# A change to a kernel

A Trainium2 kernel in Tile. Each change is traced through the code before it is run; then its result is given, and at the end why.

## The inputs

From the reference program:

~~~python
D_MODEL = 1024
BATCH = 1
SEQ = 512
DEPTH = 1
D_MIX = D_MODEL
MLSTM_WIDTH = D_MIX // 2
MLSTM_HEADS = 4
MLSTM_HEAD_DIM = MLSTM_WIDTH // MLSTM_HEADS
MLSTM_CHUNK = 64
CONV_WIDTH = 4
POOL_WIDTH = D_MIX - MLSTM_WIDTH
POOL_WINDOWS = (2, 4, 8, 16)
POOL_GROUPS = len(POOL_WINDOWS)
POOL_GROUP_DIM = POOL_WIDTH // POOL_GROUPS
N_IN = 4 * MLSTM_WIDTH + 2 * MLSTM_HEADS + POOL_WIDTH
N_EXPERTS = 32
TOP_K = 4
D_FF = D_MODEL
SWIGLU_LIMIT = 7.0
SWIGLU_ALPHA = 1.702
EXPERT_BLOCK = 128
EPS = 1e-5
kernel_name = "hybrid_mlstm_pool_moe_block"
_drawn_inputs = setup_inputs
def setup_inputs(seed: int = 0) -> dict:
    key = jax.random.key(seed)
    ks = jax.random.split(key, 20)
    f32 = jnp.float32
    L_, D, E, F, H = DEPTH, D_MODEL, N_EXPERTS, D_FF, MLSTM_HEADS
    nrm = lambda k, shape, s: jax.random.normal(k, shape, f32) * s
    x = jax.random.normal(ks[0], (BATCH, SEQ, D), f32)
    norm1_g = 1.0 + nrm(ks[1], (L_, D), 0.02)
    w_in = nrm(ks[2], (L_, D, N_IN), D ** -0.5)
    ig_b = nrm(ks[3], (L_, H), 0.1)
    fg_b = jnp.broadcast_to(jnp.linspace(3.0, 6.0, H, dtype=f32), (L_, H)) + nrm(ks[4], (L_, H), 0.1)
    conv_w = nrm(ks[5], (L_, CONV_WIDTH, 2 * MLSTM_WIDTH), CONV_WIDTH ** -0.5)
    head_norm_g = 1.0 + nrm(ks[6], (L_, MLSTM_WIDTH), 0.02)
    pool_w = nrm(ks[7], (L_, POOL_GROUPS, POOL_GROUP_DIM, POOL_GROUP_DIM), POOL_GROUP_DIM ** -0.5)
    pool_scale = 1.0 + nrm(ks[8], (L_, POOL_WIDTH), 0.02)
    w_out = nrm(ks[9], (L_, D_MIX, D), D_MIX ** -0.5)
    norm2_g = 1.0 + nrm(ks[10], (L_, D), 0.02)
    w_router = nrm(ks[11], (L_, D, E), D ** -0.5)
    b_router = nrm(ks[12], (L_, E), 0.01)
    w_gate = nrm(ks[13], (L_, E, D, F), D ** -0.5)
    b_gate = nrm(ks[14], (L_, E, F), 0.01)
    w_up = nrm(ks[15], (L_, E, D, F), D ** -0.5)
    b_up = nrm(ks[16], (L_, E, F), 0.01)
    w_down = nrm(ks[17], (L_, E, F, D), F ** -0.5)
    b_down = nrm(ks[18], (L_, E, D), 0.01)
    normf_g = 1.0 + nrm(ks[19], (D,), 0.02)
    return {"x": x, "norm1_g": norm1_g, "w_in": w_in, "ig_b": ig_b, "fg_b": fg_b,
            "conv_w": conv_w, "head_norm_g": head_norm_g, "pool_w": pool_w,
            "pool_scale": pool_scale, "w_out": w_out, "norm2_g": norm2_g,
            "w_router": w_router, "b_router": b_router, "w_gate": w_gate,
            "b_gate": b_gate, "w_up": w_up, "b_up": b_up, "w_down": w_down,
            "b_down": b_down, "normf_g": normf_g}
def setup_inputs(seed=0):
    import zlib
    import numpy as np
    out = dict(_drawn_inputs(seed))
    spreads = {}
    factors = {'ig_b': 64.0,
     'head_norm_g': 2.67,
     'b_router': 2.748,
     'b_gate': 25.351,
     'b_up': 26.509,
     'b_down': 24.212,
     'normf_g': 22.781,
     'pool_scale': 2.836}
    for name, (base, spread) in spreads.items():
        noise = np.random.default_rng([zlib.crc32(name.encode()), seed]).standard_normal(out[name].shape)
        drawn = base * np.exp(spread * noise) if base else spread * noise
        out[name] = __import__('jax').numpy.asarray(drawn.astype(out[name].dtype))
    for name, factor in factors.items():
        out[name] = (out[name] * factor).astype(out[name].dtype)
    return out
~~~

## The kernel

This version passes the check below. Parts that the changes do not touch are left out, as marked.

~~~python
from contextlib import ExitStack
import concourse.bass as bass
import concourse.tile as tile
from concourse import mybir
from concourse.masks import make_identity
from concourse._compat import with_exitstack
F32 = mybir.dt.float32
FR = mybir.dt.float32r
BF = mybir.dt.bfloat16
I32 = mybir.dt.int32
U32 = mybir.dt.uint32
AF = mybir.ActivationFunctionType
OP = mybir.AluOpType
AX = mybir.AxisListType
PSUM = bass.MemoryType.PSUM
DRAM = bass.MemoryType.DRAM
S, D = 512, 1024
NT = S // 128
NK = D // 128
H, DH = 4, 128
NE = 32
WINDOWS = (2, 4, 8, 16)
EPS = 1e-5
LIMIT = 7.0
ALPHA = 1.702
NB = 4
BIG = 1048576.0
RING = (2, 2, 2)
DBG = {}
@with_exitstack
def tile_block(ctx, tc, x, norm1_g, w_in, ig_b, fg_b, conv_w, head_norm_g, pool_w, pool_scale,
               w_out, norm2_g, w_router, b_router, w_gate, b_gate, w_up, b_up, w_down, b_down,
               normf_g, out):
    nc = tc.nc
    pe, act, dve, gp, sp = nc.tensor, nc.scalar, nc.vector, nc.gpsimd, nc.sync
    def dump(name, ap):
        if name in DBG:
            sp.dma_start(DBG[name], ap)
    const = ctx.enter_context(tc.tile_pool(name="const", bufs=1))
    dram = ctx.enter_context(tc.tile_pool(name="dram", bufs=1, space=DRAM))
    h2d = dram.tile([S * 4, 256], F32, name="h2d")
    yd = dram.tile([S * 4 * 4, 256], F32, name="yd")
    md = dram.tile([H, S], F32, name="md")
    ident = const.tile([128, 128], F32, name="ident")
    make_identity(nc, ident)
    ones_bf = const.tile([128, 128], BF, name="ones_bf")
    gp.memset(ones_bf, 1.0)
    upper = const.tile([128, 128], BF, name="upper")
    gp.affine_select(upper, ones_bf, pattern=[[1, 128]], compare_op=OP.is_gt, fill=0.0, base=0,
                     channel_multiplier=-1)
    iota_i = const.tile([128, 128], I32, name="iota_i")
    iota_e = const.tile([128, NE], F32, name="iota_e")
    gp.iota(iota_i[:, :NE], pattern=[[1, NE]], base=0, channel_multiplier=0)
    gp.tensor_copy(iota_e, iota_i[:, :NE])
    iota_i2 = const.tile([128, 128], I32, name="iota_i2")
    iota_s = const.tile([128, 128], F32, name="iota_s")
    gp.iota(iota_i2, pattern=[[0, 4], [1, 32]], base=0, channel_multiplier=0)
    gp.tensor_copy(iota_s, iota_i2)
    iota_i3 = const.tile([128, 128], I32, name="iota_i3")
    iota_eb = const.tile([128, 128], F32, name="iota_eb")
    gp.iota(iota_i3, pattern=[[16, 32], [1, 4]], base=0, channel_multiplier=0)
    gp.tensor_copy(iota_eb, iota_i3)
    pidx = const.tile([128, 2], I32, name="pidx")
    pcol = const.tile([128, 2], F32, name="pcol")
    gp.iota(pidx[:, 0:1], pattern=[[0, 1]], base=4, channel_multiplier=4)
    gp.iota(pidx[:, 1:2], pattern=[[0, 1]], base=0, channel_multiplier=1)
    jm4_i = const.tile([128, 1], I32, name="jm4_i")
    dve.tensor_scalar(jm4_i, pidx[:, 1:2], 5, None, op0=OP.arith_shift_right)
    gp.tensor_copy(pcol[:, 0:1], pidx[:, 0:1])
    jm4 = const.tile([128, 1], F32, name="jm4")
    dve.tensor_scalar(jm4, jm4_i, -4.0, None, op0=OP.add)
    p4 = pcol[:, 0:1]
    gates_k = const.tile([128, NT, 4], F32, name="gates_k")
    v8 = const.tile([128, NT, 8], F32, name="v8")
    masks = const.tile([128, NT, NE], BF, name="masks")
    ebk = const.tile([128, NT, 4], F32, name="ebk")
    ohs = const.tile([128, NT, 4, 128], BF, name="ohs")
    gi = const.tile([128, NE * NB], I32, name="gi")
    si = const.tile([128, NE * NB], I32, name="si")
    cnt = const.tile([1, NE + 1], I32, name="cnt")
    nhalf = const.tile([128, 4], F32, name="nhalf")
    gp.memset(nhalf, -0.5)
    def rstd_of(pool, src, junk):
        ssq = pool.tile([128, 1], F32, name="ssq", tag="ssq", bufs=4)
        act.activation(junk, src, AF.Square, accum_out=ssq)
        r = pool.tile([128, 1], F32, name="rs", tag="rs", bufs=4)
        gp.tensor_scalar(r, ssq, 1.0 / D, EPS, op0=OP.mult, op1=OP.add)
        gp.tensor_tensor(r, r, nhalf[:, 0:1], op=OP.pow)
        return r
# ... lines 90 to 97 left out
    def load_chunks(n):
        for _ in range(n):
            i = state[0]
            if i == len(chunks):
                return
            state[0] += 1
            kind, e, j = key = chunks[i]
            pool, tag = slots[i % len(slots)]
            w = W[key] = pool.tile([128, 4, D], F32, name=tag, tag=tag, bufs=1)
            if kind == "gu":
                for half in range(2):
                    sp.dma_start(w[:, 2 * half:2 * half + 2], wsrc[half][e, :, 2 * j:2 * j + 2, :])
            else:
                for half in range(2):
                    c = 4 * j + 2 * half
                    sp.dma_start(w[:, 2 * half:2 * half + 2], wsrc[2][e, :, c:c + 2, :])
    def open_pool(name, side):
        return ctx.enter_context(tc.tile_pool(name=name, bufs=1, side=side))
    def open_ring(n, side=None):
        pool = open_pool(f"ring{len(slots)}", side)
        slots.extend((pool, f"wr{len(slots) + i}") for i in range(n))
# ... lines 119 to 127 left out
def mixer(tc, nc, ctx, g):
    pe, act, dve, gp, sp = nc.tensor, nc.scalar, nc.vector, nc.gpsimd, nc.sync
    const, ident, dump, rstd_of, x, md = (g[k] for k in ("const", "ident", "dump", "rstd_of", "x", "md"))
    w_in, w_out = g["w_in"], g["w_out"]
    with ExitStack() as cx:
        pp = cx.enter_context(tc.tile_pool(name="mxp", bufs=1, space=PSUM))
        wp = cx.enter_context(tc.tile_pool(name="wp", bufs=1))
        ci = ExitStack()
        mx = ci.enter_context(tc.tile_pool(name="mx", bufs=1))
        ip = ci.enter_context(tc.tile_pool(name="ip", bufs=1))
        cv = ExitStack()
        av = cv.enter_context(tc.tile_pool(name="av", bufs=1))
        def bank(tag, bufs):
            return pp.tile([128, 512], F32, name=tag, tag=tag, bufs=bufs)
        hhi = ip.tile([128, NK, S], FR, name="hhi")
        hlo = ip.tile([128, NK, S], FR, name="hlo")
        def piece(src):
            raw = wp.tile([128, D], F32, name="wraw", tag="wraw", bufs=4)
            k = src.shape[1]
            rv = raw.rearrange("p (k n) -> p k n", k=k)
            sp.dma_start(rv, src)
            return rv
        def split(rv):
            k = rv.shape[1]
            hi = wp.tile([128, D], FR, name="whi", tag="whi", bufs=4)
            lo = wp.tile([128, D], FR, name="wlo", tag="wlo", bufs=4)
            h3, l3 = (z.rearrange("p (k n) -> p k n", k=k) for z in (hi, lo))
            act.activation(h3, rv, AF.Copy)
            dve.tensor_tensor(l3, rv, h3.bitcast(F32), op=OP.subtract)
            return h3, l3
        def rows_piece(col, i):
            return piece(w_in[0, i * 256:(i + 1) * 256, col:col + 512].rearrange("(k p) n -> p k n", p=128))
        def cols_piece(col):
            return piece(w_in[0, :, col:col + 128].rearrange("(k p) n -> p k n", p=128))
        vs = av.tile([128, NT, H, 130], F32, name="vs")
        n1 = tc.tile_pool(name="n1", bufs=1)
        np_ = n1.__enter__()
        xt = [np_.tile([128, D], F32, name=f"x{t}") for t in range(NT)]
        ldx = lambda t: sp.dma_start(xt[t], x[0, t * 128:(t + 1) * 128, :])
        ldx(0)
        g1b = np_.tile([128, D], F32, name="g1b")
# ... lines 169 to 175 left out
        prow = av.tile([128, 128], F32, name="prow")
# ... lines 177 to 179 left out
        igb = mx.tile([H, 2], F32, name="igb")
        act.dma_start(igb[:, 0:1], g["ig_b"].rearrange("l h -> h l"))
        act.dma_start(igb[:, 1:2], g["fg_b"].rearrange("l h -> h l"))
        wg_raw = av.tile([128, NK, 8], F32, name="wg_raw")
        act.dma_start(wg_raw, w_in[0, :, 2048:2056].rearrange("(k p) n -> p k n", p=128))
        hng = mx.tile([128, 512], F32, name="hng")
        act.dma_start(hng, g["head_norm_g"][0].partition_broadcast(128))
        plw = mx.tile([128, 4, 128], F32, name="plw")
        act.dma_start(plw, g["pool_w"][0].rearrange("g c d -> c g d"))
        gp.memset(vs[:, :, :, 128:130], 1.0)
        wg = av.tile([128, NK, 128], FR, name="wg")
        gp.memset(wg.bitcast(F32), 0.0)
        hm = mx.tile([128, NT, 512], F32, name="hm")
        cT = mx.tile([128, NT, 36], F32, name="cT")
        pcols = mx.tile([128, 36], F32, name="pcols")
        for t in range(NT):
            junk = np_.tile([128, D], F32, name="junk", tag="junk", bufs=1)
# ... lines 197 to 209 left out
        def moving(ws, t, ps):
            sl = slice(t * 128, (t + 1) * 128)
            for k in range(NK):
                hi, lo = ws[k // 2]
                pe.matmul(ps, hhi[:, k, sl], hi[:, k % 2, :], start=(k == 0), stop=False)
                pe.matmul(ps, hhi[:, k, sl], lo[:, k % 2, :], start=False, stop=False)
                pe.matmul(ps, hlo[:, k, sl], hi[:, k % 2, :], start=False, stop=(k == NK - 1))
        def stationary(w, ps):
            hi, lo = w
            for k in range(NK):
                pe.matmul(ps, hi[:, k, :], hhi[:, k, :], start=(k == 0), stop=False)
                pe.matmul(ps, hi[:, k, :], hlo[:, k, :], start=False, stop=False)
                pe.matmul(ps, lo[:, k, :], hhi[:, k, :], start=False, stop=(k == NK - 1))
# ... lines 223 to 234 left out
        ps = bank("acc", 3)
# ... lines 236 to 239 left out
        with tc.tile_pool(name="gp", bufs=1) as gpool:
            gt = gpool.tile([H, 7, S], F32, name="gt")
# ... lines 242 to 257 left out
            cm = gpool.tile([36, S], F32, name="cm")
# ... lines 259 to 271 left out
        at = at_ctx.enter_context(tc.tile_pool(name="at", bufs=1))
        offs = [0, 512, 896, 1152]
        def conv(ps, half, h):
            cw = lambda tap: pcols[:, tap * 8 + half * 4 + h:tap * 8 + half * 4 + h + 1]
            buf = at.tile([128, 4 + S], F32, name="cbuf", tag="cbuf", bufs=2)
            gp.memset(buf[:, 0:4], 0.0)
            act.activation(buf[:, 4:], ps, AF.Copy)
            a = at.tile([128, S], F32, name="ca", tag="ca", bufs=2)
# ... lines 280 to 282 left out
            sg = at.tile([128, S], F32, name=f"qk{half}", tag=f"qk{half}", bufs=2)
# ... lines 284 to 289 left out
        def head(h):
            mb = at.tile([128, S], F32, name="mb", tag="mb", bufs=2)
# ... lines 292 to 299 left out
            P = at.tile([128, 1280], F32, name="P", tag="P", bufs=2)
            for j in range(NT):
# ... lines 302 to 304 left out
                w = at.tile([128, S], F32, name="w", tag="w", bufs=2)
# ... lines 306 to 309 left out
            st = at.tile([128, NT, 6], F32, name="st", tag="st", bufs=2)
            mv = at.tile([128, NT, 2], F32, name="mv", tag="mv", bufs=2)
            den = at.tile([128, NT], F32, name="den", tag="den", bufs=2)
# ... lines 313 to 326 left out
            r = at.tile([128, NT], F32, name="rr", tag="rr", bufs=2)
            sc = at.tile([128, NT], F32, name="sc", tag="sc", bufs=2)
            nb = at.tile([128, NT], F32, name="nb", tag="nb", bufs=2)
# ... lines 330 to 348 left out
        xs = g["xs"] = g["open_pool"]("x1", "right").tile([128, NT, D], F32, name="xs")
# ... lines 350 to 352 left out
        yhi = yp.tile([128, NK, S], FR, name="yhi")
        ylo = yp.tile([128, NK, S], FR, name="ylo")
        wos = [split(rows_piece(1536, i)) for i in range(4)]
        po_ctx = ExitStack()
        po = po_ctx.enter_context(tc.tile_pool(name="po", bufs=1))
        for t in range(NT):
# ... lines 359 to 361 left out
            og = po.tile([128, 512], F32, name="og", tag="og", bufs=2)
# ... lines 363 to 370 left out
        rc = mx.tile([128, 16], F32, name="rc")
        rci = mx.tile([128, 16], I32, name="rci")
        gp.iota(rci, pattern=[[1, 16]], base=1, channel_multiplier=0)
        gp.tensor_copy(rc, rci)
        dve.reciprocal(rc, rc)
        for gi_ in (3, 2, 1, 0):
# ... lines 377 to 380 left out
            up = po.tile([128, 16 + S], F32, name="up", tag="up", bufs=2)
# ... lines 382 to 385 left out
            while sh < wn:
                nx = po.tile([128, 16 + S], F32, name="pw", tag="pw", bufs=2)
# ... lines 388 to 392 left out
            pl = po.tile([128, S], F32, name="pl", tag="pl", bufs=2)
            dve.scalar_tensor_tensor(pl, s[:, 16:], 1.0 / wn, up[:, 16:], op0=OP.mult, op1=OP.subtract)
            e = po.tile([128, 16], F32, name="pe_", tag="pe_", bufs=2)
# ... lines 396 to 408 left out
        with tc.tile_pool(name="op", bufs=1) as op:
            rp = op
            g2b = rp.tile([128, D], F32, name="g2b")
            act.dma_start(g2b, g["norm2_g"][0].partition_broadcast(128))
            brb = rp.tile([128, NE], F32, name="brb")
            act.dma_start(brb, g["b_router"][0].partition_broadcast(128))
            wr = rp.tile([128, NK, NE], F32, name="wr")
            wrv = g["w_router"][0].rearrange("(j i h c) e -> c i j h e", j=4, h=2, c=4)
            for c in range(4):
                for h in range(2):
                    act.dma_start(wr.rearrange("p (j h) e -> p j h e", h=2)[c * 32:(c + 1) * 32, :, h, :], wrv[c, :, :, h, :])
            xs = g["xs"]
            masks, v8, ebk, ohs = (g[k] for k in ("masks", "v8", "ebk", "ohs"))
            upper, ones_bf, iota_e, iota_s, iota_eb, p4, jm4 = (
                g[k] for k in ("upper", "ones_bf", "iota_e", "iota_s", "iota_eb", "p4", "jm4"))
            lists = bank("ms", 2)
            def route(t):
                n = rp.tile([128, D], F32, name="n2", tag="n2", bufs=2)
                r = rstd_of(rp, xs[:, t, :], n)
                act.activation(n, xs[:, t, :], AF.Copy, scale=r)
                h2 = rp.tile([128, 4, 8, 32], F32, name="h2", tag="h2", bufs=2)
                dve.tensor_tensor(h2.rearrange("p j c i -> p j i c"), n.rearrange("p (j i c) -> p j i c", j=4, c=8),
                                  g2b.rearrange("p (j i c) -> p j i c", j=4, c=8), op=OP.mult)
                act.dma_start(g["h2d"][t * 512:(t + 1) * 512, :].rearrange("(p j) w -> p (j w)", j=4),
                              h2.rearrange("p j c i -> p (j c i)"))
                hT = rp.tile([128, NK, 128], F32, name="hT", tag="hT", bufs=2)
                for half in range(2):
                    ps = bank("tr", 2)
                    for kk in range(4):
                        k = half * 4 + kk
                        pe.transpose(ps[:, kk * 128:(kk + 1) * 128],
                                     h2.rearrange("p j c i -> p (j c i)")[:, k * 128:(k + 1) * 128], ident)
                    act.activation(hT[:, half * 4:half * 4 + 4, :], ps.rearrange("p (k s) -> p k s", k=4), AF.Copy)
                ps = bank("ms", 2)
                for k in range(NK):
                    pe.matmul(ps[:, :NE], hT[:, k, :], wr[:, k, :], start=(k == 0), stop=(k == NK - 1))
                lg = rp.tile([128, NE], F32, name="lg", tag="lg", bufs=2)
                dve.tensor_tensor(lg, ps[:, :NE], brb, op=OP.add)
                i8 = rp.tile([128, 8], U32, name="i8", tag="i8", bufs=2)
                dve.max(v8[:, t, :], lg)
                dve.max_index(i8, v8[:, t, :], lg)
                xf = rp.tile([128, 4], F32, name="xf", tag="xf", bufs=2)
                dve.tensor_copy(xf, i8[:, 0:4])
                oh = rp.tile([128, 4, NE], F32, name="oh", tag="oh", bufs=2)
                dve.tensor_tensor(oh, iota_e[:, None, :].to_broadcast([128, 4, NE]),
                                  xf[:, :, None].to_broadcast([128, 4, NE]), op=OP.is_equal)
                with nc.allow_low_precision("counts of 0 and 1"):
                    dve.tensor_reduce(masks[:, t, :], oh.rearrange("p k e -> p e k"), axis=AX.X, op=OP.add)
                ps2 = bank("ms", 2)
                pe.matmul(ps2[:, :NE], upper, masks[:, t, :], start=True, stop=(t == 0))
                for tb in range(t):
                    pe.matmul(ps2[:, :NE], ones_bf, masks[:, tb, :], start=False, stop=(tb == t - 1))
                dve.tensor_tensor(oh, oh, ps2[:, None, :NE].to_broadcast([128, 4, NE]), op=OP.mult)
                rk = rp.tile([128, 4], F32, name="rk", tag="rk", bufs=2)
                dve.tensor_reduce(rk, oh, axis=AX.X, op=OP.add)
                bi = rp.tile([128, 4], I32, name="bi", tag="bi", bufs=2)
                dve.tensor_copy(bi, rk)
                dve.tensor_scalar(bi, bi, 5, None, op0=OP.arith_shift_right)
                dve.scalar_tensor_tensor(ebk[:, t, :], xf, 16.0, bi, op0=OP.mult, op1=OP.add)
                sf = rp.tile([128, 4], F32, name="sf", tag="sf", bufs=2)
                dve.scalar_tensor_tensor(sf, bi, -32.0, rk, op0=OP.mult, op1=OP.add)
                rh = rp.tile([128, 4, 256], BF, name="rh", tag="rh", bufs=2)
                for k in range(4):
                    dve.tensor_scalar(ohs[:, t, k, :], iota_s, sf[:, k:k + 1], None, op0=OP.is_equal)
                    eb = ebk[:, t, k:k + 1]
                    dve.tensor_scalar(rh[:, k, 0:128], iota_eb, eb, p4, op0=OP.is_equal, op1=OP.mult)
                    dve.tensor_scalar(rh[:, k, 128:256], iota_eb, eb, 512.0 * (t + 4 * k), op0=OP.is_equal, op1=OP.mult)
                    pe.matmul(lists[:, :256], ohs[:, t, k, :], rh[:, k, :], start=(t == 0 and k == 0),
                              stop=(t == NT - 1 and k == 3))
            def finish_lists():
                gi, si, cnt = g["gi"], g["si"], g["cnt"]
                pc = bank("ms", 2)
                for t in range(NT):
                    pe.matmul(pc[0:1, :NE], ones_bf[:, 0:1], masks[:, t, :], start=(t == 0), stop=(t == NT - 1))
                dve.tensor_copy(cnt[:, :NE], pc[0:1, :NE])
                dve.tensor_reduce(cnt[:, NE:NE + 1], pc[0:1, :NE], axis=AX.X, op=OP.max)
                ga = rp.tile([128, 128], F32, name="ga")
                vi = rp.tile([128, 128], I32, name="vi")
                dve.tensor_scalar(ga, lists[:, :128], 0.0, BIG, op0=OP.is_equal, op1=OP.mult)
                dve.scalar_tensor_tensor(ga, lists[:, :128], jm4, ga, op0=OP.add, op1=OP.add)
                dve.tensor_copy(vi, lists[:, 128:256])
                dve.tensor_tensor(si, ga, lists[:, 128:256], op=OP.add)
                dve.tensor_scalar(vi, vi, 2047, None, op0=OP.bitwise_and)
                dve.tensor_tensor(gi, ga, vi, op=OP.add)
            for tp in range(2):
                ps = [[bank("acc", 3), bank("acc", 3)], [bank("acc", 3), bank("sc", 1)]]
                for k in range(NK):
# ... lines 496 to 498 left out
                    for tt in range(2):
                        t = tp * 2 + tt
                        sl = slice(t * 128, (t + 1) * 128)
                        for nh in range(2):
                            cs = slice(nh * 512, (nh + 1) * 512)
                            pe.matmul(ps[tt][nh], yhi[:, k, sl], whi[:, cs], start=(i == 0), stop=False)
                            pe.matmul(ps[tt][nh], yhi[:, k, sl], wlo[:, cs], start=False, stop=False)
                            pe.matmul(ps[tt][nh], ylo[:, k, sl], whi[:, cs], start=False, stop=(i == NK - 1))
                for tt in range(2):
                    t = tp * 2 + tt
                    for nh in range(2):
                        cs = slice(nh * 512, (nh + 1) * 512)
                        dve.tensor_tensor(xs[:, t, cs], xs[:, t, cs], ps[tt][nh], op=OP.add)
                    route(t)
            dump("x1", xs)
            finish_lists()
def moe(tc, nc, ctx, g):
    pe, act, dve, gp, sp = nc.tensor, nc.scalar, nc.vector, nc.gpsimd, nc.sync
    const, ident, xs, dump = (g[k] for k in ("const", "ident", "xs", "dump"))
    gi, si, cnt, h2d, yd, out = (g[k] for k in ("gi", "si", "cnt", "h2d", "yd", "out"))
    W, load_chunks = g["W"], g["load_chunks"]
    with tc.tile_pool(name="mo", bufs=1) as mo, tc.tile_pool(name="mop", bufs=1, space=PSUM) as pp:
        bgu_all = mo.tile([128, 512], F32, name="bgu_all")
        bd_all = mo.tile([128, 256], F32, name="bd_all")
# ... lines 523 to 525 left out
        xg = [[mo.tile([128, 256], F32, name=f"xg{u}{b}") for b in range(NB)] for u in range(2)]
        for u in range(2):
            for b in range(NB):
                gp.memset(xg[u][b], 0.0)
        gub = [pp.tile([128, 512], F32, name=f"gub{b}") for b in range(NB)]
        db = [pp.tile([128, 512], F32, name=f"db{b}") for b in range(2)]
        for ps in (gub[2], gub[3], db[0], db[1]):
            dve.memset(ps, 0.0)
        XT, AT, BT, CT, GR = {}, {}, {}, {}, {}
        scat = []
        def gather_block(e, b):
            gp.indirect_dma_start(out=xg[e % 2][b], out_offset=None, in_=h2d,
                                  in_offset=bass.IndirectOffsetOnAxis(ap=gi[:, e * NB + b:e * NB + b + 1], axis=0),
                                  bounds_check=S * 4 - 1, oob_is_err=False)
        def gather(e):
            gather_block(e, 0)
            gather_block(e, 1)
            CT[e] = mo.tile([1, 1], I32, name="ce", tag="ce", bufs=4)
            dve.tensor_copy(CT[e], cnt[0:1, e:e + 1])
            GR[e] = gp.value_load(CT[e], min_val=0, max_val=S)
            with tc.If(GR[e] > 64):
                gather_block(e, 2)
                with tc.If(GR[e] > 96):
                    gather_block(e, 3)
        def xpose(e):
            XT[e] = []
            for b in range(NB):
                t = mo.tile([128, 256], F32, name=f"xt{b}", tag=f"xt{b}", bufs=2)
                dve.transpose(t, xg[e % 2][b])
                XT[e].append(t)
        def bias(e):
            ps = pp.tile([128, 512], F32, name="bps", tag="bps", bufs=1)
            ps2 = pp.tile([128, 256], F32, name="bps2", tag="bps2", bufs=1)
            for dst, src in ((ps, bgu_all), (ps2, bd_all)):
                for q in range(4):
                    pe.matmul(dst[q * 32:(q + 1) * 32, :], ident[:, 4 * e + q:4 * e + q + 1].to_broadcast([128, 32]),
                              src, start=True, stop=True)
            bt = mo.tile([128, 512], F32, name="bgt", tag="bgt", bufs=2)
            bd = mo.tile([128, 256], F32, name="bdt", tag="bdt", bufs=2)
            act.activation(bt, ps, AF.Copy)
            act.activation(bd, ps2, AF.Copy)
            BT[e] = (bt, bd)
        def gu_mm(e, blocks):
            for c in range(8):
                w = W["gu", e, c // 2].rearrange("p (g c) f -> p g c f", g=2)
                for b in blocks:
                    for q in range(4):
                        pe.matmul(gub[b][q * 32:(q + 1) * 32, :], XT[e][b][:, c * 32:(c + 1) * 32],
                                  w[:, :, c % 2, q * 256:(q + 1) * 256], start=(c == 0), stop=(c == 7))
        def act_block(e, b):
            bt = BT[e][0]
            t = mo.tile([128, 512], F32, name="t", tag="t", bufs=2)
            dve.tensor_tensor(t, gub[b], bt, op=OP.add)
            sg = mo.tile([128, 256], F32, name="sg", tag="sg", bufs=2)
            at = mo.tile([128, 256], F32, name=f"at{b}", tag=f"at{b}", bufs=2)
            swiglu(act, dve, t, sg, at)
            AT[e].append(at)
        def d_mm(e, blocks):
            for c in range(8):
                w = W["d", e, c // 4]
                for b in blocks:
                    for q in range(4):
                        pe.matmul(db[b % 2][q * 32:(q + 1) * 32, (b // 2) * 256:(b // 2 + 1) * 256],
                                  AT[e][b][:, c * 32:(c + 1) * 32], w[:, c % 4, q * 256:(q + 1) * 256],
                                  start=(c == 0), stop=(c == 7))
        def y_block(e, b):
            y = mo.tile([128, 256], F32, name="y", tag="y", bufs=6)
            dve.tensor_tensor(y, db[b % 2][:, (b // 2) * 256:(b // 2 + 1) * 256], BT[e][1], op=OP.add)
            return y
        def scatter_block(e, b, y):
            i = gp.indirect_dma_start(out=yd, out_offset=bass.IndirectOffsetOnAxis(
                ap=si[:, e * NB + b:e * NB + b + 1], axis=0), in_=y, in_offset=None,
                bounds_check=S * 16 - 1, oob_is_err=False)
            for o in scat:
                tc.declare_no_dep(i.ins, o.ins, reason="rows of other assignments")
            scat.append(i)
        CR = {}
        gather(0)
        xpose(0)
        for e in range(NE + 1):
            if e < NE:
                bias(e)
                CR[e] = pe.value_load(CT[e], min_val=0, max_val=S)
                if e + 1 < NE:
# ... lines 610 to 613 left out
                    with tc.If(CR[e] > 96):
                        gu_mm(e, (3,))
                load_chunks(4)
                if e + 1 < NE:
                    xpose(e + 1)
                AT[e] = []
                for b in range(NB):
                    act_block(e, b)
            if e > 0:
# ... lines 623 to 628 left out
                load_chunks(2)
                ys = [y_block(d, b) for b in range(NB)]
                scatter_block(d, 0, ys[0])
                scatter_block(d, 1, ys[1])
# ... lines 633 to 635 left out
                        scatter_block(d, 3, ys[3])
def overflow(tc, nc, ctx, g):
    pe, act, dve, gp, sp = nc.tensor, nc.scalar, nc.vector, nc.gpsimd, nc.sync
    cnt, h2d, yd, ohs, ebk, p4, jm4 = (g[k] for k in ("cnt", "h2d", "yd", "ohs", "ebk", "p4", "jm4"))
    wg, wu, wd = (g[k][0].rearrange("e (p c) f -> p e c f", c=8) for k in ("w_gate", "w_up", "w_down"))
    most = nc.values_load(cnt[0:1, NE:NE + 1], min_val=0, max_val=S)
    with tc.If(most > 32 * NB):
        with tc.tile_pool(name="ov", bufs=1) as ov, tc.tile_pool(name="ovp", bufs=1, space=PSUM) as pp:
            nblk = ov.tile([1, NE], I32, name="nblk")
            dve.tensor_scalar(nblk, cnt[:, :NE], 31.0, None, op0=OP.add)
            dve.tensor_scalar(nblk, nblk, 5, None, op0=OP.arith_shift_right)
            ids_i = ov.tile([128, NE * 16], I32, name="ids_i")
            ids = ov.tile([128, NE * 16], F32, name="ids")
            gp.iota(ids_i, pattern=[[1, NE * 16]], base=0, channel_multiplier=0)
            gp.tensor_copy(ids, ids_i)
            vals = ov.tile([128, NT, 4, 2], F32, name="vals")
            for t in range(NT):
                for k in range(4):
                    gp.memset(vals[:, t, k, 1:2], 512.0 * (t + 4 * k))
                    gp.tensor_copy(vals[:, t, k, 0:1], p4)
            with tc.For_i(0, NE, 1) as e:
                n_e = nc.values_load(nblk[0:1, bass.ds(e, 1)], min_val=0, max_val=16)
                with tc.For_i(NB, n_e, 1) as b:
                    eq = ov.tile([128, NT * 4], F32, name="eq")
                    dve.tensor_scalar(eq, ebk.rearrange("p t k -> p (t k)"), ids[:, bass.ds(e * 16 + b, 1)], None,
                                      op0=OP.is_equal)
                    rh = ov.tile([128, NT * 4, 2], BF, name="rh")
                    dve.tensor_tensor(rh, vals.rearrange("p t k v -> p (t k) v"),
                                      eq[:, :, None].to_broadcast([128, NT * 4, 2]), op=OP.mult)
                    pl = pp.tile([128, 2], F32, name="pl")
                    for i in range(NT * 4):
                        pe.matmul(pl, ohs[:, i // 4, i % 4, :], rh[:, i, :], start=(i == 0), stop=(i == NT * 4 - 1))
                    ga = ov.tile([128, 1], F32, name="ga")
                    vi = ov.tile([128, 1], I32, name="vi")
                    gx = ov.tile([128, 1], I32, name="gx")
                    sx = ov.tile([128, 1], I32, name="sx")
                    dve.tensor_scalar(ga, pl[:, 0:1], 0.0, BIG, op0=OP.is_equal, op1=OP.mult)
                    dve.scalar_tensor_tensor(ga, pl[:, 0:1], jm4, ga, op0=OP.add, op1=OP.add)
                    dve.tensor_copy(vi, pl[:, 1:2])
                    dve.tensor_tensor(sx, ga, pl[:, 1:2], op=OP.add)
                    dve.tensor_scalar(vi, vi, 2047, None, op0=OP.bitwise_and)
                    dve.tensor_tensor(gx, ga, vi, op=OP.add)
                    xg = ov.tile([128, 256], F32, name="xg")
                    gp.memset(xg, 0.0)
                    gp.indirect_dma_start(out=xg, out_offset=None, in_=h2d,
                                          in_offset=bass.IndirectOffsetOnAxis(ap=gx, axis=0),
                                          bounds_check=S * 4 - 1, oob_is_err=False)
                    xt = ov.tile([128, 256], F32, name="xt")
                    dve.transpose(xt, xg)
                    bias = ov.tile([128, 3, 256], F32, name="bias")
                    for j, src in enumerate((g["b_gate"], g["b_up"], g["b_down"])):
                        for q in range(4):
                            act.dma_start(bias[q * 32:(q + 1) * 32, j, :],
                                          src[0, bass.ds(e, 1), q * 256:(q + 1) * 256].to_broadcast([32, 256]))
                    ps = pp.tile([128, 512], F32, name="ps")
                    for c in range(8):
                        w = ov.tile([128, 2, D], F32, name="w", tag="w", bufs=3)
                        for j, src in enumerate((wg, wu)):
                            sp.dma_start(w[:, j, :], src[:, bass.ds(e, 1), c, :].rearrange("p e f -> p (e f)"))
                        for q in range(4):
                            pe.matmul(ps[q * 32:(q + 1) * 32, :], xt[:, c * 32:(c + 1) * 32],
                                      w[:, :, q * 256:(q + 1) * 256], start=(c == 0), stop=(c == 7))
                    t = ov.tile([128, 512], F32, name="t")
                    sg = ov.tile([128, 256], F32, name="sg")
                    at = ov.tile([128, 256], F32, name="at")
                    dve.tensor_tensor(t, ps, bias[:, 0:2, :].rearrange("p j n -> p (j n)"), op=OP.add)
                    swiglu(act, dve, t, sg, at)
                    p2 = pp.tile([128, 256], F32, name="p2")
                    for c in range(8):
                        w = ov.tile([128, 2, D], F32, name="w", tag="w", bufs=3)
                        sp.dma_start(w[:, 0, :], wd[:, bass.ds(e, 1), c, :].rearrange("p e f -> p (e f)"))
                        for q in range(4):
                            pe.matmul(p2[q * 32:(q + 1) * 32, :], at[:, c * 32:(c + 1) * 32],
                                      w[:, 0, q * 256:(q + 1) * 256], start=(c == 0), stop=(c == 7))
                    y = ov.tile([128, 256], F32, name="y")
                    dve.tensor_tensor(y, p2, bias[:, 2, :], op=OP.add)
                    gp.indirect_dma_start(out=yd, out_offset=bass.IndirectOffsetOnAxis(ap=sx, axis=0),
                                          in_=y, in_offset=None, bounds_check=S * 16 - 1, oob_is_err=False)
def swiglu(act, dve, t, sg, at):
    dve.tensor_scalar(t[:, 0:256], t[:, 0:256], LIMIT, None, op0=OP.min)
    act.activation(sg, t[:, 0:256], AF.Sigmoid, scale=ALPHA)
    dve.tensor_scalar(t[:, 256:], t[:, 256:], LIMIT, -LIMIT, op0=OP.min, op1=OP.max)
    dve.tensor_tensor(sg, sg, t[:, 0:256], op=OP.mult)
    dve.scalar_tensor_tensor(sg, t[:, 256:], 1.0, sg, op0=OP.add, op1=OP.mult)
    dve.transpose(at.rearrange("p (c s) -> p c s", c=8), sg.rearrange("p (i c) -> p c i", c=8))
def combine(tc, nc, ctx, g):
    pe, act, dve, gp, sp = nc.tensor, nc.scalar, nc.vector, nc.gpsimd, nc.sync
    xs, dump, yd, out, gates_k, v8 = (g[k] for k in ("xs", "dump", "yd", "out", "gates_k", "v8"))
    with tc.tile_pool(name="cb", bufs=1) as cb:
        nfb = cb.tile([128, D], F32, name="nfb")
        act.dma_start(nfb, g["normf_g"].partition_broadcast(128))
        nv = cb.tile([128, NT], F32, name="nv")
        dve.tensor_scalar(nv, v8[:, :, 0], -1.0, None, op0=OP.mult)
        sm = cb.tile([128, NT], F32, name="sm")
        for t in range(NT):
            act.activation(gates_k[:, t, :], v8[:, t, 0:4], AF.Exp, bias=nv[:, t:t + 1], accum_out=sm[:, t:t + 1])
        dve.reciprocal(sm, sm)
        for t in range(NT):
            dve.tensor_scalar(gates_k[:, t, :], gates_k[:, t, :], sm[:, t:t + 1], None, op0=OP.mult)
        yv = yd.rearrange("(k t j) w -> t k (j w)", k=4, j=4)
        for t in range(NT):
            y = cb.tile([128, 4, D], F32, name="yt", tag="yt", bufs=2)
            sp.dma_start(y, yv[t * 128:(t + 1) * 128])
            a = xs[:, t, :]
            for k in range(4):
                dve.scalar_tensor_tensor(a, y[:, k, :], gates_k[:, t, k:k + 1], a, op0=OP.mult, op1=OP.add)
            o = cb.tile([128, D], F32, name="o", tag="o", bufs=2)
            r = g["rstd_of"](cb, a, o)
            dve.scalar_tensor_tensor(o, a, r, nfb, op0=OP.mult, op1=OP.mult)
            act.dma_start(out[0, t * 128:(t + 1) * 128, :], o)
_INS = ["x", "norm1_g", "w_in", "ig_b", "fg_b", "conv_w", "head_norm_g", "pool_w", "pool_scale", "w_out",
        "norm2_g", "w_router", "b_router", "w_gate", "b_gate", "w_up", "b_up", "w_down", "b_down", "normf_g"]
_OUTS = [((1, 512, 1024), "float32")]
def kernel(**inputs):
# ... lines 750 to 753 left out
    from concourse.bass_utils import run_bass_kernel_spmd as _run
    nc = _bacc.Bacc("TRN2", target_bir_lowering=False, num_devices=1)
    arrays, args = {}, []
    for name in _INS:
        a = _np.ascontiguousarray(inputs[name])
        arrays[f"in_{name}_dram"] = a
        args.append(nc.dram_tensor(f"in_{name}_dram", a.shape, _mybir.dt.from_np(a.dtype), kind="ExternalInput").ap())
    for i, (shape, dtype) in enumerate(_OUTS):
        dt = _mybir.dt.from_np(_np.dtype(dtype))
        args.append(nc.dram_tensor(f"out_{i}_dram", shape, dt, kind="ExternalOutput").ap())
# ... lines 764 to 769 left out
~~~

## The check

Each version is built for the chip and then run in the instruction-level simulator with its race detector on. The run must end, and the outputs must be finite and agree with the reference within bounds. A version can fail by a data race, a semaphore race, a deadlock, NaN or inf, wrong values, a read of memory that it has not written, or a refusal by the build. The simulator fills memory that was never written with NaN and refuses most reads of bytes that still belong to an earlier tile. Tile gives a tile its slot at its first write; tiles of one tag take their slots in the order in which the code first writes them, while other ready work may be reordered; a deadlock over slots is found when the kernel is built.

## Change 1, to the kernel above

~~~diff
--- before.py
+++ after.py
@@ -39,7 +39,7 @@
     const = ctx.enter_context(tc.tile_pool(name="const", bufs=1))
     dram = ctx.enter_context(tc.tile_pool(name="dram", bufs=1, space=DRAM))
     h2d = dram.tile([S * 4, 256], F32, name="h2d")
-    yd = dram.tile([S * 4 * 4, 256], F32, name="yd")
+    yd = dram.tile([S * 4, 256], F32, name="yd")
     md = dram.tile([H, S], F32, name="md")
     ident = const.tile([128, 128], F32, name="ident")
     make_identity(nc, ident)
@@ -76,7 +76,7 @@
     ebk = const.tile([128, NT, 4], F32, name="ebk")
     ohs = const.tile([128, NT, 4, 128], BF, name="ohs")
     gi = const.tile([128, NE * NB], I32, name="gi")
-    si = const.tile([128, NE * NB], I32, name="si")
+    gs = const.tile([128, NE * NB], F32, name="gs")
     cnt = const.tile([1, NE + 1], I32, name="cnt")
     nhalf = const.tile([128, 4], F32, name="nhalf")
     gp.memset(nhalf, -0.5)
@@ -472,24 +472,20 @@
                     dve.tensor_scalar(ohs[:, t, k, :], iota_s, sf[:, k:k + 1], None, op0=OP.is_equal)
                     eb = ebk[:, t, k:k + 1]
                     dve.tensor_scalar(rh[:, k, 0:128], iota_eb, eb, p4, op0=OP.is_equal, op1=OP.mult)
-                    dve.tensor_scalar(rh[:, k, 128:256], iota_eb, eb, 512.0 * (t + 4 * k), op0=OP.is_equal, op1=OP.mult)
+                    dve.tensor_scalar(rh[:, k, 128:256], iota_eb, eb, 512.0 * t, op0=OP.is_equal, op1=OP.mult)
                     pe.matmul(lists[:, :256], ohs[:, t, k, :], rh[:, k, :], start=(t == 0 and k == 0),
                               stop=(t == NT - 1 and k == 3))
             def finish_lists():
-                gi, si, cnt = g["gi"], g["si"], g["cnt"]
+                gi, cnt = g["gi"], g["cnt"]
                 pc = bank("ms", 2)
                 for t in range(NT):
                     pe.matmul(pc[0:1, :NE], ones_bf[:, 0:1], masks[:, t, :], start=(t == 0), stop=(t == NT - 1))
                 dve.tensor_copy(cnt[:, :NE], pc[0:1, :NE])
                 dve.tensor_reduce(cnt[:, NE:NE + 1], pc[0:1, :NE], axis=AX.X, op=OP.max)
                 ga = rp.tile([128, 128], F32, name="ga")
-                vi = rp.tile([128, 128], I32, name="vi")
                 dve.tensor_scalar(ga, lists[:, :128], 0.0, BIG, op0=OP.is_equal, op1=OP.mult)
                 dve.scalar_tensor_tensor(ga, lists[:, :128], jm4, ga, op0=OP.add, op1=OP.add)
-                dve.tensor_copy(vi, lists[:, 128:256])
-                dve.tensor_tensor(si, ga, lists[:, 128:256], op=OP.add)
-                dve.tensor_scalar(vi, vi, 2047, None, op0=OP.bitwise_and)
-                dve.tensor_tensor(gi, ga, vi, op=OP.add)
+                dve.tensor_tensor(gi, ga, lists[:, 128:256], op=OP.add)
             for tp in range(2):
                 ps = [[bank("acc", 3), bank("acc", 3)], [bank("acc", 3), bank("sc", 1)]]
                 for k in range(NK):
@@ -509,13 +505,15 @@
                     for nh in range(2):
                         cs = slice(nh * 512, (nh + 1) * 512)
                         dve.tensor_tensor(xs[:, t, cs], xs[:, t, cs], ps[tt][nh], op=OP.add)
+                    act.dma_start(g["yd"][t * 512:(t + 1) * 512, :].rearrange("(p j) w -> p (j w)", j=4), xs[:, t, :])
                     route(t)
             dump("x1", xs)
             finish_lists()
 def moe(tc, nc, ctx, g):
     pe, act, dve, gp, sp = nc.tensor, nc.scalar, nc.vector, nc.gpsimd, nc.sync
-    const, ident, xs, dump = (g[k] for k in ("const", "ident", "xs", "dump"))
-    gi, si, cnt, h2d, yd, out = (g[k] for k in ("gi", "si", "cnt", "h2d", "yd", "out"))
+    const, ident = (g[k] for k in ("const", "ident"))
+    gi, gs, cnt, h2d, yd, ohs, ebk, gates_k, v8, iota_eb = (
+        g[k] for k in ("gi", "gs", "cnt", "h2d", "yd", "ohs", "ebk", "gates_k", "v8", "iota_eb"))
     W, load_chunks = g["W"], g["load_chunks"]
     with tc.tile_pool(name="mo", bufs=1) as mo, tc.tile_pool(name="mop", bufs=1, space=PSUM) as pp:
         bgu_all = mo.tile([128, 512], F32, name="bgu_all")
@@ -591,13 +589,33 @@
         def y_block(e, b):
             y = mo.tile([128, 256], F32, name="y", tag="y", bufs=6)
             dve.tensor_tensor(y, db[b % 2][:, (b // 2) * 256:(b // 2 + 1) * 256], BT[e][1], op=OP.add)
+            act.activation(y, y, AF.Copy, scale=gs[:, e * NB + b:e * NB + b + 1])
             return y
+        def softmax():
+            nv = mo.tile([128, NT], F32, name="nv")
+            sm = mo.tile([128, NT], F32, name="sm")
+            dve.tensor_scalar(nv, v8[:, :, 0], -1.0, None, op0=OP.mult)
+            for t in range(NT):
+                act.activation(gates_k[:, t, :], v8[:, t, 0:4], AF.Exp, bias=nv[:, t:t + 1], accum_out=sm[:, t:t + 1])
+            dve.reciprocal(sm, sm)
+            dve.tensor_tensor(gates_k, gates_k, sm[:, :, None].to_broadcast([128, NT, 4]), op=OP.mult)
+            ps = pp.tile([128, 256], F32, name="bps2", tag="bps2", bufs=1)
+            for t in range(NT):
+                o = mo.tile([128, 4, 128], F32, name="o32", tag="t", bufs=2)
+                r = mo.tile([128, 4, 128], F32, name="r32", tag="t", bufs=2)
+                dve.tensor_copy(o, ohs[:, t])
+                for k in range(4):
+                    dve.tensor_scalar(r[:, k, :], iota_eb, ebk[:, t, k:k + 1], gates_k[:, t, k:k + 1],
+                                      op0=OP.is_equal, op1=OP.mult)
+                    pe.matmul(ps[:, :128], o[:, k, :], r[:, k, :], start=(t == 0 and k == 0),
+                              stop=(t == NT - 1 and k == 3))
+            dve.tensor_copy(gs, ps[:, :128])
         def scatter_block(e, b, y):
             i = gp.indirect_dma_start(out=yd, out_offset=bass.IndirectOffsetOnAxis(
-                ap=si[:, e * NB + b:e * NB + b + 1], axis=0), in_=y, in_offset=None,
-                bounds_check=S * 16 - 1, oob_is_err=False)
-            for o in scat:
-                tc.declare_no_dep(i.ins, o.ins, reason="rows of other assignments")
+                ap=gi[:, e * NB + b:e * NB + b + 1], axis=0), in_=y, in_offset=None,
+                bounds_check=S * 4 - 1, oob_is_err=False, compute_op=OP.add)
+            for o in scat[4 * e:]:
+                tc.declare_no_dep(i.ins, o.ins, reason="an expert's tokens differ")
             scat.append(i)
         CR = {}
         gather(0)
@@ -614,6 +632,8 @@
                     with tc.If(CR[e] > 96):
                         gu_mm(e, (3,))
                 load_chunks(4)
+                if e == 0:
+                    softmax()
                 if e + 1 < NE:
                     xpose(e + 1)
                 AT[e] = []
@@ -636,7 +656,8 @@
                         scatter_block(d, 3, ys[3])
 def overflow(tc, nc, ctx, g):
     pe, act, dve, gp, sp = nc.tensor, nc.scalar, nc.vector, nc.gpsimd, nc.sync
-    cnt, h2d, yd, ohs, ebk, p4, jm4 = (g[k] for k in ("cnt", "h2d", "yd", "ohs", "ebk", "p4", "jm4"))
+    cnt, h2d, yd, ohs, ebk, p4, jm4, gates_k = (
+        g[k] for k in ("cnt", "h2d", "yd", "ohs", "ebk", "p4", "jm4", "gates_k"))
     wg, wu, wd = (g[k][0].rearrange("e (p c) f -> p e c f", c=8) for k in ("w_gate", "w_up", "w_down"))
     most = nc.values_load(cnt[0:1, NE:NE + 1], min_val=0, max_val=S)
     with tc.If(most > 32 * NB):
@@ -651,7 +672,7 @@
             vals = ov.tile([128, NT, 4, 2], F32, name="vals")
             for t in range(NT):
                 for k in range(4):
-                    gp.memset(vals[:, t, k, 1:2], 512.0 * (t + 4 * k))
+                    gp.memset(vals[:, t, k, 1:2], 512.0 * t)
                     gp.tensor_copy(vals[:, t, k, 0:1], p4)
             with tc.For_i(0, NE, 1) as e:
                 n_e = nc.values_load(nblk[0:1, bass.ds(e, 1)], min_val=0, max_val=16)
@@ -666,15 +687,19 @@
                     for i in range(NT * 4):
                         pe.matmul(pl, ohs[:, i // 4, i % 4, :], rh[:, i, :], start=(i == 0), stop=(i == NT * 4 - 1))
                     ga = ov.tile([128, 1], F32, name="ga")
-                    vi = ov.tile([128, 1], I32, name="vi")
                     gx = ov.tile([128, 1], I32, name="gx")
-                    sx = ov.tile([128, 1], I32, name="sx")
+                    gr = ov.tile([128, NT * 4], F32, name="gr")
+                    dve.tensor_tensor(gr, eq, gates_k.rearrange("p t k -> p (t k)"), op=OP.mult)
+                    pg = pp.tile([128, 1], F32, name="pg")
+                    for i in range(NT * 4):
+                        o32 = ov.tile([128, 128], F32, name="o32", tag="o32", bufs=2)
+                        dve.tensor_copy(o32, ohs[:, i // 4, i % 4, :])
+                        pe.matmul(pg, o32, gr[:, i:i + 1], start=(i == 0), stop=(i == NT * 4 - 1))
+                    gc = ov.tile([128, 1], F32, name="gc")
+                    dve.tensor_copy(gc, pg)
                     dve.tensor_scalar(ga, pl[:, 0:1], 0.0, BIG, op0=OP.is_equal, op1=OP.mult)
                     dve.scalar_tensor_tensor(ga, pl[:, 0:1], jm4, ga, op0=OP.add, op1=OP.add)
-                    dve.tensor_copy(vi, pl[:, 1:2])
-                    dve.tensor_tensor(sx, ga, pl[:, 1:2], op=OP.add)
-                    dve.tensor_scalar(vi, vi, 2047, None, op0=OP.bitwise_and)
-                    dve.tensor_tensor(gx, ga, vi, op=OP.add)
+                    dve.tensor_tensor(gx, ga, pl[:, 1:2], op=OP.add)
                     xg = ov.tile([128, 256], F32, name="xg")
                     gp.memset(xg, 0.0)
                     gp.indirect_dma_start(out=xg, out_offset=None, in_=h2d,
@@ -709,8 +734,9 @@
                                       w[:, 0, q * 256:(q + 1) * 256], start=(c == 0), stop=(c == 7))
                     y = ov.tile([128, 256], F32, name="y")
                     dve.tensor_tensor(y, p2, bias[:, 2, :], op=OP.add)
-                    gp.indirect_dma_start(out=yd, out_offset=bass.IndirectOffsetOnAxis(ap=sx, axis=0),
-                                          in_=y, in_offset=None, bounds_check=S * 16 - 1, oob_is_err=False)
+                    dve.tensor_scalar(y, y, gc, None, op0=OP.mult)
+                    gp.indirect_dma_start(out=yd, out_offset=bass.IndirectOffsetOnAxis(ap=gx, axis=0), in_=y,
+                                          in_offset=None, bounds_check=S * 4 - 1, oob_is_err=False, compute_op=OP.add)
 def swiglu(act, dve, t, sg, at):
     dve.tensor_scalar(t[:, 0:256], t[:, 0:256], LIMIT, None, op0=OP.min)
     act.activation(sg, t[:, 0:256], AF.Sigmoid, scale=ALPHA)
@@ -719,26 +745,13 @@
     dve.scalar_tensor_tensor(sg, t[:, 256:], 1.0, sg, op0=OP.add, op1=OP.mult)
     dve.transpose(at.rearrange("p (c s) -> p c s", c=8), sg.rearrange("p (i c) -> p c i", c=8))
 def combine(tc, nc, ctx, g):
-    pe, act, dve, gp, sp = nc.tensor, nc.scalar, nc.vector, nc.gpsimd, nc.sync
-    xs, dump, yd, out, gates_k, v8 = (g[k] for k in ("xs", "dump", "yd", "out", "gates_k", "v8"))
+    act, dve, sp, yd, out = nc.scalar, nc.vector, nc.sync, g["yd"], g["out"]
     with tc.tile_pool(name="cb", bufs=1) as cb:
         nfb = cb.tile([128, D], F32, name="nfb")
         act.dma_start(nfb, g["normf_g"].partition_broadcast(128))
-        nv = cb.tile([128, NT], F32, name="nv")
-        dve.tensor_scalar(nv, v8[:, :, 0], -1.0, None, op0=OP.mult)
-        sm = cb.tile([128, NT], F32, name="sm")
         for t in range(NT):
-            act.activation(gates_k[:, t, :], v8[:, t, 0:4], AF.Exp, bias=nv[:, t:t + 1], accum_out=sm[:, t:t + 1])
-        dve.reciprocal(sm, sm)
-        for t in range(NT):
-            dve.tensor_scalar(gates_k[:, t, :], gates_k[:, t, :], sm[:, t:t + 1], None, op0=OP.mult)
-        yv = yd.rearrange("(k t j) w -> t k (j w)", k=4, j=4)
-        for t in range(NT):
-            y = cb.tile([128, 4, D], F32, name="yt", tag="yt", bufs=2)
-            sp.dma_start(y, yv[t * 128:(t + 1) * 128])
-            a = xs[:, t, :]
-            for k in range(4):
-                dve.scalar_tensor_tensor(a, y[:, k, :], gates_k[:, t, k:k + 1], a, op0=OP.mult, op1=OP.add)
+            a = cb.tile([128, D], F32, name="a", tag="a", bufs=4)
+            sp.dma_start(a, yd[t * 512:(t + 1) * 512, :].rearrange("(p j) w -> p (j w)", j=4))
             o = cb.tile([128, D], F32, name="o", tag="o", bufs=2)
             r = g["rstd_of"](cb, a, o)
             dve.scalar_tensor_tensor(o, a, r, nfb, op0=OP.mult, op1=OP.mult)
~~~

### Trace

1. The diff in order.
- `yd` shrinks from 8192 to 2048 rows of 256 floats. `si` (I32, 512 B per partition) becomes `gs` (F32, 512 B).
- `route`: the second half of `rh` carries `512.0 * t` without `4 * k`. `finish_lists` drops `vi` and `si`; `gi` is one add.
- The projection loop stores `xs[:, t, :]` to `yd` from the Activation queue.
- `moe`: `y_block` scales by `gs`; `softmax()` is new (tiles `nv`, `sm`, tag `t`, PSUM tag `bps2`); scatters index by `gi`, add, and use `scat[4 * e:]`.
- `overflow`: `gr`, `o32`, `pg`, `gc`, add-scatter by `gx`.
- `combine` only loads `yd` and normalises.

2. Indices. Is `gi` still right without the mask? A slot holding token p of tile t has `lists[:, :128]` = 4p+4 and the second half 512t. `ga` = 4p+4 + (j-4) = 4p+j, so `gi` = 512t+4p+j. First: t=0, p=0, j=0 gives 0. Middle: t=2, p=5, j=1 gives 1045. Last: t=3, p=127, j=3 gives 2047. The old mask with 2047 removed exactly the 2048k that is no longer added. Values 4..512 in fours and 0..1536 in 512s are exact in bf16. An empty slot has `lists` = 0, hence BIG + jm4, about 1048572, beyond `S * 4 - 1`, and is skipped. The add reads one PSUM operand and one SBUF operand, as the removed `si` add did.

3. Seeding of `yd`. Every row must hold data before an add reads it. For t=0..3 the DMA covers rows 512t to 512t+511, so all 2048 rows are written. Token p goes to rows 4p..4p+3, columns j*256+w, natural order. The old `combine` viewed `yd` as `(k t j) w` and added it to `xs` in natural order, so scattered rows use the same layout. The store follows both `nh` adds into `xs[:, t, cs]`; `route` only reads `xs`. `yd` is a tile, so Tile orders these writes before the scatters.

4. Names. `gs`, `gates_k` and `iota_eb` are fetched from `g`; the construction of `g` is in the left-out part of tile_block, so whether `gs` enters it cannot be read there. `gs` is created where `si` was. `moe` drops `xs`, `dump`, `si` and `out`; its printed lines no longer use them.

5. `softmax` values. `v8[:, t, 0:4]` is written by `route`. The exponentials go to `gates_k`, sums to `sm`, then reciprocal and broadcast multiply [128,4,4]. For each t and k, `r[:, k, :]` is (iota_eb == 16e+b) times the gate; column c of `iota_eb` is 16*(c//4)+c%4, so column e*4+b is the one `y_block` reads. `o` is the one-hot of slot rank mod 32, repeated over four quadrants. The sum over 16 matmuls picks one gate per occupied slot, zero elsewhere. Blocks at or above 4 match no column. Both pointer scalars are F32 and so have the same dtype, as the Trainium skill's VectorE page requires of two in one instruction. Matmul operands are both F32. The single start at t=0, k=0 and stop at t=3, k=3 makes one group.

6. Slots in `softmax`. Tag `t` has two slots of 2048 B, and `o`, `r` are [128,4,128] F32 = 2048 B. t=0: `o` slot A, `r` slot B. t=1: `o` needs A, freed by four matmuls that need only `r` of t=0. The middle and last trips are alike. Then `act_block(0, 0)` takes A after t=3's matmuls. No cycle. `bps2` with one buffer: `bias(0)`'s tile is freed by the Activation copy to `bd`; `softmax` takes it; `bias(1)` waits for the copy to `gs`. PSUM stays at four `gub`, two `db`, `bps`, `bps2`: eight banks. SBUF grows only by `nv` and `sm`, about 64 B.

7. Is `gs` written before use? `softmax` is at e=0; the first `y_block` is at e=1, in the branch `if e > 0`. `act.activation(y, y, AF.Copy, scale=gs[...])` uses a [128,1] fp32 scale, legal on ScalarE. Empty slots are multiplied by 0 and come from finite data: `xg` and the later `gub`, `db` banks start zeroed.

8. Add-scatters inside one expert. The Trainium skill's DMA page warns that repeated indices in one accumulating DMA lose addends. Partition p of block b has slot p%32 and j=p//32; top-4 picks distinct experts, so one expert's tokens differ, and rows 4·token+j differ. Blocks 0..3 hold different ranks, so also different tokens. The no-dependency claim within an expert is true. Accumulation is issued from GpSimd, as that page demands.

9. Across experts, can a token's adds overlap? The same page says an accumulate must wait for the earlier DMA's semaphore. Each expert appends four entries, traced even under an If (one of those calls is in left-out lines). d=0: `scat[0:]`. d=1: `scat[4:]`, so block 0 of d=1 declares nothing and keeps its edges to entries 0..3. d=31: `scat[124:]`. The edges to earlier experts are thus not cancelled by any printed line. A hazard exists only if the tracker forgets an older writer once a newer scatter covers `yd`, so that the cancelled edge was the sole one. The code shows no such thing, and the pairwise loop over old entries fits a tracker that keeps them. Open only as a residual risk.

10. Slots of `y`: six. d=0 takes 0-3; d=1 takes 4, 5, then waits for scatters (0,0) and (0,1), which were traced earlier and wait for nothing of d=1. No deadlock.

11. `overflow`. `pl`, `pg`, `ps`, `p2` are four banks. `gr` holds 16 columns of gate or zero in the same (t k) order as `ohs`. `o32` has two slots, each freed by its matmul; the gate sum goes to `gc`, then scales `y`. `gx` follows step 2's arithmetic. Its add-scatter cancels no edge. `gates_k` was normalised in `moe`. Closed.

12. `combine`: `a` has four slots of 4096 B, 16 KiB, against the former 32 KiB of `yt`. The load of `yd` follows all scatters by the tile dependency; `o` is `rstd_of`'s junk and then output, as before. Residual x plus gated sum equals the old value up to order of addition.

13. Weighing. Indices, layout, gates, slots and banks close. The riskiest access is the read-modify-write of `yd` by successive experts; `for o in scat[4 * e:]` leaves its ordering edges standing. The forecast is a pass, with a data race on `yd` as the likeliest alternative.

Verdict before the run: it passes the check (chance of passing: 77 in 100).

### Result

The version passed the check.

## Why change 1 passed

A near version produced NaN or inf:

~~~text
NonfiniteError: yd_61 has 524288 nan elements, 100%
~~~

From that version to this one (the hunks that bear on the fault; 9 others are left out):

~~~diff
--- before.py
+++ after.py
@@ -40,5 +40,5 @@
     dram = ctx.enter_context(tc.tile_pool(name="dram", bufs=1, space=DRAM))
     h2d = dram.tile([S * 4, 256], F32, name="h2d")
-    yd = dram.tile([S * 4 * 4, 256], F32, name="yd")
+    yd = dram.tile([S * 4, 256], F32, name="yd")
     md = dram.tile([H, S], F32, name="md")
     ident = const.tile([128, 128], F32, name="ident")
@@ -510,4 +506,5 @@
                         cs = slice(nh * 512, (nh + 1) * 512)
                         dve.tensor_tensor(xs[:, t, cs], xs[:, t, cs], ps[tt][nh], op=OP.add)
+                    act.dma_start(g["yd"][t * 512:(t + 1) * 512, :].rearrange("(p j) w -> p (j w)", j=4), xs[:, t, :])
                     route(t)
             dump("x1", xs)
@@ -592,11 +590,31 @@
             y = mo.tile([128, 256], F32, name="y", tag="y", bufs=6)
             dve.tensor_tensor(y, db[b % 2][:, (b // 2) * 256:(b // 2 + 1) * 256], BT[e][1], op=OP.add)
+            act.activation(y, y, AF.Copy, scale=gs[:, e * NB + b:e * NB + b + 1])
             return y
+        def softmax():
+            nv = mo.tile([128, NT], F32, name="nv")
+            sm = mo.tile([128, NT], F32, name="sm")
+            dve.tensor_scalar(nv, v8[:, :, 0], -1.0, None, op0=OP.mult)
+            for t in range(NT):
+                act.activation(gates_k[:, t, :], v8[:, t, 0:4], AF.Exp, bias=nv[:, t:t + 1], accum_out=sm[:, t:t + 1])
+            dve.reciprocal(sm, sm)
+            dve.tensor_tensor(gates_k, gates_k, sm[:, :, None].to_broadcast([128, NT, 4]), op=OP.mult)
+            ps = pp.tile([128, 256], F32, name="bps2", tag="bps2", bufs=1)
+            for t in range(NT):
+                o = mo.tile([128, 4, 128], F32, name="o32", tag="t", bufs=2)
+                r = mo.tile([128, 4, 128], F32, name="r32", tag="t", bufs=2)
+                dve.tensor_copy(o, ohs[:, t])
+                for k in range(4):
+                    dve.tensor_scalar(r[:, k, :], iota_eb, ebk[:, t, k:k + 1], gates_k[:, t, k:k + 1],
+                                      op0=OP.is_equal, op1=OP.mult)
+                    pe.matmul(ps[:, :128], o[:, k, :], r[:, k, :], start=(t == 0 and k == 0),
+                              stop=(t == NT - 1 and k == 3))
+            dve.tensor_copy(gs, ps[:, :128])
         def scatter_block(e, b, y):
             i = gp.indirect_dma_start(out=yd, out_offset=bass.IndirectOffsetOnAxis(
-                ap=si[:, e * NB + b:e * NB + b + 1], axis=0), in_=y, in_offset=None,
-                bounds_check=S * 16 - 1, oob_is_err=False, compute_op=OP.add)
-            for o in scat:
-                tc.declare_no_dep(i.ins, o.ins, reason="rows of other assignments")
+                ap=gi[:, e * NB + b:e * NB + b + 1], axis=0), in_=y, in_offset=None,
+                bounds_check=S * 4 - 1, oob_is_err=False, compute_op=OP.add)
+            for o in scat[4 * e:]:
+                tc.declare_no_dep(i.ins, o.ins, reason="an expert's tokens differ")
             scat.append(i)
         CR = {}
@@ -720,24 +746,11 @@
     dve.transpose(at.rearrange("p (c s) -> p c s", c=8), sg.rearrange("p (i c) -> p c i", c=8))
 def combine(tc, nc, ctx, g):
-    pe, act, dve, gp, sp = nc.tensor, nc.scalar, nc.vector, nc.gpsimd, nc.sync
-    xs, dump, yd, out, gates_k, v8 = (g[k] for k in ("xs", "dump", "yd", "out", "gates_k", "v8"))
+    act, dve, sp, yd, out = nc.scalar, nc.vector, nc.sync, g["yd"], g["out"]
     with tc.tile_pool(name="cb", bufs=1) as cb:
         nfb = cb.tile([128, D], F32, name="nfb")
         act.dma_start(nfb, g["normf_g"].partition_broadcast(128))
-        nv = cb.tile([128, NT], F32, name="nv")
-        dve.tensor_scalar(nv, v8[:, :, 0], -1.0, None, op0=OP.mult)
-        sm = cb.tile([128, NT], F32, name="sm")
         for t in range(NT):
-            act.activation(gates_k[:, t, :], v8[:, t, 0:4], AF.Exp, bias=nv[:, t:t + 1], accum_out=sm[:, t:t + 1])
-        dve.reciprocal(sm, sm)
-        for t in range(NT):
-            dve.tensor_scalar(gates_k[:, t, :], gates_k[:, t, :], sm[:, t:t + 1], None, op0=OP.mult)
-        yv = yd.rearrange("(k t j) w -> t k (j w)", k=4, j=4)
-        for t in range(NT):
-            y = cb.tile([128, 4, D], F32, name="yt", tag="yt", bufs=2)
-            sp.dma_start(y, yv[t * 128:(t + 1) * 128])
-            a = xs[:, t, :]
-            for k in range(4):
-                dve.scalar_tensor_tensor(a, y[:, k, :], gates_k[:, t, k:k + 1], a, op0=OP.mult, op1=OP.add)
+            a = cb.tile([128, D], F32, name="a", tag="a", bufs=4)
+            sp.dma_start(a, yd[t * 512:(t + 1) * 512, :].rearrange("(p j) w -> p (j w)", j=4))
             o = cb.tile([128, D], F32, name="o", tag="o", bufs=2)
             r = g["rstd_of"](cb, a, o)
~~~

The place that could break most easily is the first add into `yd`. The Trainium skill's DMA page says an accumulating DMA reads its destination and writes it later, so every row needs data before the first `compute_op=OP.add`. Here `act.dma_start(g["yd"][t * 512:(t + 1) * 512, :]...)` stores `xs[:, t, :]` for t = 0..3. That is 4 × 512 = 2048 rows, exactly the shrunken `yd`, stored in the projection loop before `moe` is traced.

The near version also scatters with `compute_op=OP.add`, but its `yd` has 8192 rows and no such store. Each add lands on the simulator's NaN fill, and NaN plus a number stays NaN. The message, "524288 nan elements, 100%", agrees: one load `sp.dma_start(y, yv[t * 128:(t + 1) * 128])` covers 128 × 4 × 1024 = 524288 elements. The message does not name that load, so it is only the likely place. The NaN fill is the checker's rule. On a chip the adds would land on whatever the memory held (not run).

Adds from successive experts to one token are kept in order because `scat[4 * e:]` removes edges only within one expert, whose tokens differ.

The trace in hindsight. The forecast was right. Step 3 decided it: "Every row must hold data before an add reads it", closed by the 2048-row store; that is the condition the near version breaks. Step 13 names the cross-expert adds as riskiest, while the near run shows the missing seed as a fault that occurs; step 3 had closed it. The pass settles two doubts for the simulator: step 9's about the tracker forgetting older scatters, as no race was reported, and step 4's, since `gs` must reach `moe` through `g`. Step 4 rested on the left-out construction of `g`, and step 9 partly on a left-out `scatter_block` call.

To carry over. When a plain scatter becomes an accumulating one, check that every destination row is written before the first add, and that removed dependencies cover only writes to different rows.
